# A change to a kernel

A Trainium2 kernel in Tile. Each change is traced through the code before it is run; then its result is given, and at the end why.

## The inputs

From the reference program:

~~~python
D_MODEL = 1024
BATCH = 1
SEQ = 1024
DEPTH = 2
N_ATTN_HEADS = 4
QK_NOPE_DIM = 128
QK_ROPE_DIM = 64
QK_HEAD_DIM = QK_NOPE_DIM + QK_ROPE_DIM
V_HEAD_DIM = 128
Q_RANK = 256
KV_RANK = 128
ATTN_WIDTH = N_ATTN_HEADS * V_HEAD_DIM
ROPE_THETA = 10000.0
Q_BLOCK = 128
CONV_CH = 512
CONV_WIDTH = 31
CONV_PAD = CONV_WIDTH // 2
D_MIX = ATTN_WIDTH + CONV_CH
IN_WIDTH = Q_RANK + KV_RANK + QK_ROPE_DIM + 2 * CONV_CH
N_EXPERTS = 16
CAPACITY_FACTOR = 2
EXPERT_FF = 1024
N_MOD = 6
EPS = 1e-6
DEPTH_2 = 1
HEAD_DIM = 64
D_A = D_MODEL // 4
D_B = 3 * D_MODEL // 8
D_C = 3 * D_MODEL // 8
D_MIX_2 = D_A + D_B + D_C
N_HEADS_A = D_A // HEAD_DIM
N_BLOCKS_B = D_B // HEAD_DIM
N_HEADS_C = D_C // HEAD_DIM
CHUNK = 128
CONV_B = 4
LRU_C = 8.0
LORA_W = 64
LORA_A = 64
LORA_G = 128
D_FF = 2816
CONV_FF = 3
LN_EPS = 1e-5
GN_EPS = 64e-5
P_A = 2 * D_A
P_B = 2 * D_B
P_C = 3 * D_C + LORA_W + LORA_A + LORA_G
P_IN = P_A + P_B + P_C
_first_inputs = second_inputs
_drawn_inputs = setup_inputs
def setup_inputs(seed=0):
    out = dict(first_inputs(seed))
    for name, value in second_inputs(seed + 1).items():
        if name != "x":
            out[name + "_2"] = value
    return out
def setup_inputs(seed=0):
    import zlib
    import numpy as np
    out = dict(_drawn_inputs(seed))
    spreads = {}
    factors = {'q_latent_g': 8.0,
     'q_head_g': 8.0,
     'k_head_g': 7.7,
     'conv_b': 3.987,
     'conv_norm_b': 7.432,
     'rwkv_k_k_2': 5.958,
     'rwkv_ln_w_2': 2.809,
     'rwkv_ln_b_2': 2.916}
    for name, (base, spread) in spreads.items():
        noise = np.random.default_rng([zlib.crc32(name.encode()), seed]).standard_normal(out[name].shape)
        drawn = base * np.exp(spread * noise) if base else spread * noise
        out[name] = __import__('jax').numpy.asarray(drawn.astype(out[name].dtype))
    for name, factor in factors.items():
        out[name] = (out[name] * factor).astype(out[name].dtype)
    return out
~~~

## The kernel

This version passes the check below. Parts that the changes do not touch are left out, as marked.

~~~python
import math
from contextlib import ExitStack, contextmanager
import numpy as np
import concourse.bass as bass
import concourse.tile as tile
from concourse import mybir
F32 = mybir.dt.float32
F32R = mybir.dt.float32r
I32 = mybir.dt.int32
U32 = mybir.dt.uint32
AF = mybir.ActivationFunctionType
OP = mybir.AluOpType
AX = mybir.AxisListType
PSUM = bass.MemoryType.PSUM
DRAM = bass.MemoryType.DRAM
# ... lines 16 to 18 left out
NT = 8
H = 4
# ... lines 21 to 32 left out
VOFF = {}
_o = 0
for _l in range(2):
    for _n, _c in VEC1:
        VOFF[(_n, _l)] = (_o, _c)
        _o += _c
for _n, _c in VEC2:
    VOFF[(_n, 2)] = (_o, _c)
    _o += _c
NVEC = _o
def bc(ap, axis, n):
    sh = list(ap.shape)
# ... lines 45 to 50 stand in the diff
        self.nc = tc.nc
        self.I = I
        self.out = out
        self.stop = stop
        self.dbg = dbg or {}
    @contextmanager
    def later(self, n):
        self.tc.cur_priority = self.tc.cur_priority + n
        yield
        self.tc.cur_priority = self.tc.cur_priority - n
    def vec(self, name, l, i=None, n=1):
        o, c = VOFF[(name, l)]
        if i is None:
            return self.vecs[:, o:o + c]
        return self.vecs[:, o + i:o + i + n]
    def unit(self, dt=F32, shape=None, name="u", pool=None):
        return (pool or self.up).tile(shape or [128, 1024], dt, tag="u", name=name)
    def ebuf(self, name, n, dt=F32R, shape=None):
        return self.up.tile(shape or [128, 1024], dt, tag=name, name=name, bufs=n)
    def split(self, src, hi, lo, scale=None, eng="s"):
        nc = self.nc
        if scale is None:
            if eng == "s":
                nc.scalar.activation(hi, src, AF.Copy)
            else:
                nc.vector.tensor_copy(hi, src)
            nc.vector.tensor_tensor(lo, src, hi.bitcast(F32), OP.subtract)
        else:
            if eng == "s":
                nc.scalar.activation(hi, src, AF.Copy, scale=scale)
            else:
                nc.vector.tensor_scalar(hi, src, scale, None, OP.mult)
            nc.vector.scalar_tensor_tensor(lo, src, scale, hi.bitcast(F32), OP.mult, OP.subtract)
    def raw(self, ap):
        t = self.rawp.tile([128, 2048], F32, tag="raw", name="raw")
        n = ap.shape[1]
        self.nc.sync.dma_start(t[:, :n], ap)
        return t
    def wsplit(self, src, scale=None):
        n = src.shape[1]
        wh = self.wp.tile([128, 1024], F32R, tag="wh", name="wh")
        wl = self.wp.tile([128, 1024], F32R, tag="wl", name="wl")
        self.split(src, wh[:, :n], wl[:, :n], scale)
        return wh, wl
    def stream(self, loads, ahead):
        def run():
            for load, widths in loads:
                r, o = load(), 0
                for w in widths:
                    yield self.wsplit(r[:, o:o + w])
                    o += w
        self.wit, self.wbuf, self.ahead = run(), [], ahead
    def wfill(self):
        while len(self.wbuf) < self.ahead:
            t = next(self.wit, None)
            if t is None:
                return
            self.wbuf.append(t)
    def wnext(self):
        if not self.wbuf:
            self.wbuf.append(next(self.wit))
# ... lines 112 to 114 left out
    def rsqrt(self, out, in_, scale, eps_ap):
        self.nc.scalar.activation(out, in_, AF.Sqrt, scale=scale, bias=eps_ap)
        self.nc.vector.reciprocal(out, out)
    def setup(self, ctx):
        tc, nc, I = self.tc, self.nc, self.I
        cp = self.cp = ctx.enter_context(tc.tile_pool(name="const", bufs=1))
        self.dp = ctx.enter_context(tc.tile_pool(name="dram", bufs=1, space=DRAM))
        self.vecs = cp.tile([128, NVEC], F32, name="vecs")
        nc.scalar.dma_start(self.vecs, I["vecs"])
        self.ident = cp.tile([128, 128], F32, name="ident")
        ones = self.ones = cp.tile([128, 128], F32, name="ones")
        nc.vector.memset(ones, 1.0)
        nc.gpsimd.affine_select(self.ident, ones, pattern=[[-1, 128]], compare_op=OP.is_equal, fill=0.0, base=0,
                                channel_multiplier=1)
# ... lines 129 to 156 left out
        ps = self.ps1.tile([128, 512], F32, tag="b1", name="modps")
# ... lines 158 to 167 left out
        pt = self.ps1.tile([128, 4, 128], F32, tag="b1", name="modpt")
# ... lines 169 to 179 left out
    def queue_mods(self, s, cgs):
        def run():
            for cg in cgs:
                yield from self.mods_steps(s, cg)
        self.modq = run()
    def mods_next(self, n):
        for _ in range(n):
# ... lines 187 to 199 left out
        self.sps = self.ps1.tile([128, 256], F32, tag="b1", name="ssq")
    def sum_squares(self, ps, ones, src, start, stop):
        for half in range(2):
            sq = self.mp.tile([128, 512], F32, tag="sq", name="sq", bufs=2)
# ... lines 204 to 215 left out
        prs = self.ps2.tile([128, 1024], F32, tag="b2", name="prs")
# ... lines 217 to 221 left out
        hh = [self.unit(F32R, name=f"hh{k}") for k in range(8)]
        hl = [self.unit(F32R, name=f"hl{k}") for k in range(8)]
# ... lines 224 to 233 left out
    def fmm(self, ps, wh, wl, hh, hl, start=True, stop=True, n=8):
        mm = self.nc.tensor.matmul
        for k in range(n):
            st, sp = start and k == 0, stop and k == n - 1
# ... lines 238 to 307 left out
        mm = nc.tensor.matmul
        wg, wa = w
        pg = self.ps2.tile([128, 1024], F32, tag="b2", name="pg")
        pa = self.ps2.tile([128, 1024], F32, tag="b2", name="pa")
# ... lines 312 to 322 left out
        nc.scalar.activation(t, pg, AF.Tanh, scale=0.5)
# ... lines 324 to 347 left out
            pm = self.ps1.tile([128, 512], F32, tag="b1", name="cvm")
# ... lines 349 to 353 left out
        pv = self.ps1.tile([128, 256], F32, tag="b1", name="cvv")
        for c in range(4):
            self.sum_squares(pv, self.ones512, accs[c], c == 0, c == 3)
        cr = self.ap_.tile([128, 256], F32, name="cr")
# ... lines 358 to 361 left out
            ps = self.ps1.tile([128, 256], F32, tag="b1", name="crp")
# ... lines 363 to 384 left out
        def flip(t, c):
            ts = slice(t * 128, t * 128 + 128)
            pt = self.ps1.tile([128, 512], F32, tag="b1", name="pct")
            for i in range(3):
                nc.tensor.transpose(pt[:, i * 128:(i + 1) * 128], c[:, i * 128:(i + 1) * 128], self.ident)
            for i in range(3):
                self.split(pt[:, i * 128:(i + 1) * 128], self.cTh[i][:, ts], self.cTl[i][:, ts])
# ... lines 392 to 394 left out
            ps = self.ps1.tile([128, 512], F32, tag="b1", name="pat")
# ... lines 396 to 407 left out
                junk = self.mp.tile([128, 256], F32, tag="sq", name="junk", bufs=2)
# ... lines 409 to 435 left out
        mm = nc.tensor.matmul
# ... lines 437 to 440 left out
        sq = ap_.tile([128, 2, H, 8], F32, name="ssqh")
        for t in range(NT):
            ts = slice(t * 128, t * 128 + 128)
            pq = self.ps2.tile([128, 1024], F32, tag="b2", name="pq")
# ... lines 445 to 450 left out
            junk = self.mp.tile([128, 256], F32, tag="sq", name="junk", bufs=2)
# ... lines 452 to 458 left out
                pk = self.ps1.tile([128, 512], F32, tag="b1", name="pk")
# ... lines 460 to 503 left out
            ps = self.ps1.tile([128, 512], F32, tag="b1", name="ptr")
# ... lines 505 to 518 left out
        for ps, s in self.transp([k[:, t] for t in range(8)]):
# ... lines 520 to 522 left out
        for ps, s in self.transp([krd[:, t] for t in range(8)]):
# ... lines 524 to 535 left out
        for ps, s in self.transp([self.qr[h][t // 4][:, t % 4, 0:128] for t in range(8)]):
# ... lines 537 to 539 left out
        for ps, s in self.transp([qrd[:, t].rearrange("p b c -> p (b c)") for t in range(8)]):
# ... lines 541 to 547 left out
        mm = nc.tensor.matmul
        kh, kl, kd, kdl, qh, ql, qs, vh, vl = pre
        qsl = slice(qt * 128, qt * 128 + 128)
        sc = self.ps2.tile([128, 1024], F32, tag="b2", name="sc")
# ... lines 552 to 558 left out
        st = self.mp.tile([128, 4], F32, tag="st", name="st", bufs=4)
# ... lines 560 to 563 left out
        nc.scalar.activation(p, p, AF.Copy, scale=st[:, 2:3])
# ... lines 565 to 569 left out
        pt = self.ps2.tile([128, 1024], F32, tag="b2", name="ppt")
# ... lines 571 to 578 left out
        mm = nc.tensor.matmul
        pres = [[] for _ in range(H)]
        for _ in self.head_prep(l, 0, pres[0]):
# ... lines 582 to 610 left out
                po = self.ps1.tile([128, 256], F32, tag="b1", name="po")
# ... lines 612 to 635 left out
                        ps = self.ps2.tile([128, 1024], F32, tag="b2", name="pout")
# ... lines 637 to 655 left out
        ps = self.ps1.tile([128, 16], F32, tag="b1", name="plb")
# ... lines 657 to 661 left out
        self.plog = self.ps1.tile([128, 256], F32, tag="b1", name="plog")
# ... lines 663 to 669 left out
    def load_x(self, src):
        x = [self.unit(name=f"x{k}", pool=self.xp) for k in range(8)]
        for k in range(8):
            self.nc.gpsimd.dma_start(x[k], src[:, k])
        return x
# ... lines 675 to 683 left out
    def mixer1(self, l, x, xd, rs):
        tc, nc = self.tc, self.nc
        with ExitStack() as es:
# ... lines 687 to 734 left out
            with ExitStack() as e2:
                self.ps2 = e2.enter_context(tc.tile_pool(name=f"op2_{l}", bufs=2, space=PSUM))
                self.ps1 = e2.enter_context(tc.tile_pool(name=f"op1_{l}", bufs=4, space=PSUM))
# ... lines 738 to 748 left out
        nc, mp, ps1 = self.nc, self.rp, self.ps1
# ... lines 750 to 755 left out
        pt = ps1.tile([128, 2, 4, 32], F32, tag="b1", name="plt")
# ... lines 757 to 772 left out
        pr = self.ps2.tile([128, 1024], F32, tag="b2", name="prep")
        for t in range(8):
            nc.tensor.transpose(pr[:, t * 128:(t + 1) * 128], ar[:, t].rearrange("p j e -> p (j e)"), self.ident)
        pseg = ps1.tile([128, 128], F32, tag="b1", name="pseg")
# ... lines 777 to 803 left out
            pc = ps1.tile([128, 8], F32, tag="b1", name="pcn")
# ... lines 805 to 821 left out
        gt = mp.tile([128, 128], F32, name="gt")
# ... lines 823 to 825 left out
        nc.vector.tensor_scalar(gt, seg, thr, 0.0, OP.is_gt, OP.add, accum_out=c2[:, 0:1])
        nc.vector.tensor_scalar(eq, seg, thr, 0.0, OP.is_equal, OP.add, accum_out=c2[:, 1:2])
        pc = ps1.tile([128, 2, 2], F32, tag="b1", name="pcs")
# ... lines 829 to 843 left out
        pp = ps1.tile([128, 128], F32, tag="b1", name="ppm")
# ... lines 845 to 852 left out
        ps = self.ps1.tile([128, 512], F32, tag="b1", name="ph2")
        for j in range(4):
            nc.tensor.transpose(ps[:, j * 128:(j + 1) * 128], h2[g * 4 + j][:, t * 128:(t + 1) * 128], self.ident)
        st = self.rp.tile([128, 512], F32, tag="h2t", name="h2t", bufs=4)
# ... lines 857 to 865 left out
        ps = self.ps1.tile([128, 4], F32, tag="bx", name="pidx", bufs=2)
# ... lines 867 to 886 left out
        def load(ap):
            def run():
                t = self.rawp.tile([128, 2048], F32, tag="raw", name="raww")
                self.nc.sync.dma_start(t.rearrange("p (a b) -> p a b", a=ap.shape[1]), ap)
                return t
            return run
# ... lines 893 to 902 left out
        mm = nc.tensor.matmul
        xh, xl = xin
        hh, hl = (self.ebuf(n, 1, shape=[128, 8, 128]) for n in ("hidh", "hidl"))
# ... lines 906 to 913 left out
            pgu = [self.ps1.tile([128, 512], F32, tag="b1", name=n) for n in ("pg", "pu")]
# ... lines 915 to 926 left out
            sg = self.mp.tile([128, 512], F32, tag="sq", name="sg", bufs=2)
# ... lines 928 to 935 left out
        py = self.ps2.tile([128, 1024], F32, tag="b2", name="py")
# ... lines 937 to 952 left out
        yh, yl = (self.ebuf(n, self.gs_) for n in ("yh", "yl"))
# ... lines 954 to 963 left out
                ps = self.ps1.tile([128, 512], F32, tag="b1", name="psc")
# ... lines 965 to 1009 left out
    def shift_mix(self, ps, i, name, pool=None):
        nc = self.nc
        m = self.unit(name=name, pool=pool)
        nc.scalar.activation(m, ps, AF.Copy, scale=self.omu[:, i:i + 1])
# ... lines 1014 to 1022 left out
        ps = self.ps2.tile([128, 1024], F32, tag="b2", name="pin2")
# ... lines 1024 to 1062 left out
                pr = self.ps1.tile([128, 512], F32, tag="b1", name="pr")
                nc.tensor.matmul(pr, bd[:, c], xr[:, sl], start=True, stop=True)
                nc.scalar.activation(r[:, sl], pr, AF.Sigmoid, bias=v("lru_b_a", c))
                px = self.ps1.tile([128, 512], F32, tag="b1", name="px")
# ... lines 1067 to 1080 left out
    def sgu(self, hh, hl):
# ... lines 1082 to 1102 left out
        vt = [self.unit(shape=[128, 4, 256], name="sguv") for _ in range(2)]
        st = ap_.tile([128, 8, 4], F32, name="sgust")
        for t in range(NT):
            ts = slice(t * 128, t * 128 + 128)
            ps = self.ps1.tile([128, 256], F32, tag="b1", name="psv")
# ... lines 1108 to 1118 left out
            sq = self.mp.tile([128, 256], F32, tag="sq", name="sgsq", bufs=2)
# ... lines 1120 to 1127 left out
            pm = self.ps2.tile([128, 8, 128], F32, tag="b2", name="psm")
# ... lines 1129 to 1137 left out
    def rwkv_pre(self, hh, hl):
# ... lines 1139 to 1159 left out
        for t in range(NT):
            pg = self.ps1.tile([128, 384], F32, tag="b1", name="pgt")
            nc.tensor.matmul(pg, xg[:, t * 128:(t + 1) * 128], wa2[:, 1], start=True, stop=True)
            gt = self.mp.tile([128, 384], F32, tag="nt", name="gt", bufs=2)
            nc.scalar.activation(gt, pg, AF.Copy)
            nc.gpsimd.dma_start(self.gd[:, t], gt)
        self.wkd = self.dp.tile([8, 128, 3, 5, 128], F32, name="wkd")
        st = lambda q, g, t: nc.gpsimd.dma_start(self.wkd[:, :, g, q].rearrange("c p t -> p c t"),
                                                 t.rearrange("p (c t) -> p c t", c=8))
        self.bon = self.ao.tile([128, 8, 6], F32, name="bon")
        cums = ap_.tile([128, 3, 2, 8], F32, name="cums")
        self.ec = self.ao.tile([128, 3, 8], F32, name="ec")
        late = []
        for g in range(3):
# ... lines 1174 to 1179 left out
            for half in range(2):
                sl = slice(half * 512, half * 512 + 512)
                sq = self.mp.tile([128, 512], F32, tag="sq", name="kksq", bufs=2)
                nc.scalar.activation(sq, kk[:, sl], AF.Square)
                pn = self.ps1.tile([128, 512], F32, tag="b1", name="pn")
# ... lines 1185 to 1188 left out
            for half in range(2):
                sl = slice(half * 512, half * 512 + 512)
                pz = self.ps1.tile([128, 512], F32, tag="b1", name="pz")
                nc.tensor.matmul(pz, wa2[0:64, 0, gs], xwa[0:64, sl], start=True, stop=True)
                nc.scalar.activation(lw[:, sl], pz, AF.Sigmoid, bias=v("rwkv_w0", g))
                pa = self.ps1.tile([128, 512], F32, tag="b1", name="paa")
                nc.tensor.matmul(pa, wa2[64:128, 0, gs], xwa[64:128, sl], start=True, stop=True)
                nc.scalar.activation(a[:, sl], pa, AF.Sigmoid, bias=v("rwkv_a0", g))
            vv = self.shift_mix(self.in2(4 + g * 3, hh, hl), 6 + g, "rv", self.xp)
            st(4, g, vv)
# ... lines 1199 to 1207 left out
            def bonus(g=g, kn=kn):
                pb = self.ps1.tile([128, 8, 64], F32, tag="b1", name="pbon")
                for t in range(NT):
                    nc.tensor.matmul(pb[:, t], kn[:, t * 128:(t + 1) * 128], blk[:, 32:96], start=True, stop=True)
                nc.scalar.activation(self.bon[:, :, g * 2], pb[:, :, 0], AF.Copy)
                nc.scalar.activation(self.bon[:, :, g * 2 + 1], pb[:, :, 32], AF.Copy)
            late.append(bonus)
            nc.vector.tensor_scalar(lw, lw, -math.exp(-0.5), None, OP.mult)
            cum = self.unit(shape=[128, 8, 128], name="cum")
# ... lines 1217 to 1219 left out
            nc.vector.tensor_tensor(cums[:, g, 1], cum[:, :, 127], cum[:, :, 63], OP.subtract)
            nc.vector.tensor_tensor(cum, cum, bc(cums[:, g, 0].unsqueeze(2), 2, 128), OP.subtract)
            cf = cum.rearrange("p a b -> p (a b)")
            nc.vector.tensor_tensor(lw, cf, lw, OP.subtract)
# ... lines 1224 to 1226 left out
            st(1, g, kk)
            nc.scalar.activation(lw, cf, AF.Exp)
            nc.vector.tensor_tensor(r, r, lw, OP.mult)
            st(0, g, r)
            nc.scalar.activation(lw, cf, AF.Exp, scale=-1.0)
            nc.vector.tensor_tensor(k, k, lw, OP.mult)
            st(3, g, k)
            nc.vector.tensor_tensor(a, a, lw, OP.mult)
            st(2, g, a)
            nc.vector.tensor_tensor(self.ec[:, g, 0:7], cums[:, g, 1, 0:7], cums[:, g, 0, 1:8], OP.add)
            nc.scalar.activation(self.ec[:, g, 0:7], self.ec[:, g, 0:7], AF.Exp)
        return late
    def wkv(self):
        nc, ap_ = self.nc, self.ap_
        mm = nc.tensor.matmul
        wk = self.wk
        lm = ap_.tile([128, 1, 128], mybir.dt.uint8, name="lmask")
        lf = wk.tile([128, 128], F32, tag="wsq", name="lmf")
        nc.scalar.dma_start(lf, self.I["lmask"])
        nc.vector.tensor_copy(lm[:, 0], lf)
        cm = ap_.tile([128, 4, 128], F32, name="cmask")
        nc.vector.memset(cm, 1.0)
        for i in range(4):
            nc.gpsimd.affine_select(cm[:, i], cm[:, i], pattern=[[1, 128]], compare_op=OP.is_ge, fill=0.0,
                                    base=-(i % 2), channel_multiplier=-1)
        i2 = ap_.tile([128, 64], F32, name="i2")
        nc.vector.tensor_tensor(i2, self.ident[:, 0:64], self.ident[:, 64:128], OP.add)
        i16 = ap_.tile([48, 16, 16], F32, name="i16")
        nc.vector.memset(i16, 1.0)
        nc.gpsimd.affine_select(i16, i16, pattern=[[1, 16], [-1, 16]], compare_op=OP.is_equal, fill=0.0, base=0,
                                channel_multiplier=0)
        lnr = ap_.tile([128, 2, 6, 64], F32, name="lnr")
# ... lines 1259 to 1268 stand in the diff
        nc.gpsimd.memset(z, 0.0)
# ... lines 1270 to 1453 stand in the diff
            pool = lambda n, b, **kw: es.enter_context(tc.tile_pool(name=f"b2{n}", bufs=b, **kw))
            self.mp = pool("mp", 1)
            self.ao = pool("ao", 1)
            self.in2_raw = None
            with ExitStack() as e2:
                self.up = e2.enter_context(tc.tile_pool(name="b2u", bufs=24))
                self.ps2 = e2.enter_context(tc.tile_pool(name="b2ps2", bufs=3, space=PSUM))
                self.ps1 = e2.enter_context(tc.tile_pool(name="b2ps1", bufs=2, space=PSUM))
                self.ap_ = e2.enter_context(tc.tile_pool(name="b2ap", bufs=1))
# ... lines 1463 to 1506 stand in the diff
        nc = self.nc
        w = n * 128
        for q in range(8 // mper):
            r = self.raw(self.I[f"w_out_2{part}"][q])
            for j in range(mper):
                m = q * mper + j
                wh, wl = self.wsplit(r[:, j * w:(j + 1) * w])
                ps = self.ps2.tile([128, 1024], F32, tag="b2", name="po2")
                self.fmm(ps, wh, wl, hh, hl, n=n)
                nc.vector.scalar_tensor_tensor(x[m], ps, self.gate(2, 0, m), x[m], OP.mult, OP.add)
                if part:
                    self.ssq_add(x[m], m)
    def ffn(self, x, rs):
        tc, nc = self.tc, self.nc
        with ExitStack() as es:
            pool = lambda n, b, **kw: es.enter_context(tc.tile_pool(name=f"f{n}", bufs=b, **kw))
            self.ps2 = pool("ps2_", 3, space=PSUM)
# ... lines 1524 to 1526 left out
            self.up = pool("u", 29)
            hh, hl = self.norm_split(x, rs, 2, 1)
            o, _ = VOFF[("ffn_conv_w", 2)]
            c0 = 0
            for gi, n in enumerate((6, 6, 5, 5)):
                hid = []
                for c in range(c0, c0 + n):
                    r = self.raw(self.I["ffn_up"][c])
                    wg = self.wsplit(r[:, 0:1024])
                    pg = self.ps2.tile([128, 1024], F32, tag="b2", name="pfg")
                    self.fmm(pg, wg[0], wg[1], hh, hl)
                    wv = self.wsplit(r[:, 1024:2048])
                    pv = self.ps2.tile([128, 1024], F32, tag="b2", name="pfv")
# ... lines 1540 to 1542 left out
                    nc.scalar.activation(a, pg, AF.Identity, scale=cw[:, 2:3], bias=self.vec("ffn_conv_b", 2, c))
# ... lines 1544 to 1548 left out
                    h, l_ = self.unit(F32R, name="fh"), self.unit(F32R, name="fl")
                    self.split(a, h, l_)
                    hid.append((h, l_))
# ... lines 1552 to 1554 left out
                src = self.I["ffn_dnA"][gi] if n == 6 else self.I["ffn_dnB"][gi - 2]
                w = n * 128
                for q in range(4):
                    r = self.raw(src[q])
                    for j in range(2):
                        m = q * 2 + j
                        wh, wl = self.wsplit(r[:, j * w:(j + 1) * w])
                        ps = self.ps2.tile([128, 1024], F32, tag="b2", name="pfd")
# ... lines 1563 to 1569 left out
    def final(self, x, rs):
        tc, nc = self.tc, self.nc
        with ExitStack() as es:
            self.ps2 = es.enter_context(tc.tile_pool(name="fin2", bufs=1, space=PSUM))
# ... lines 1574 to 1579 left out
def body(tc, I, out, stop=None, dbg=None):
    nc = tc.nc
    with ExitStack() as ctx:
        K = Body(tc, I, out, stop, dbg)
        K.setup(ctx)
        K.xp = ctx.enter_context(tc.tile_pool(name="xp", bufs=8))
        xd = I["x"]
# ... lines 1587 to 1593 left out
        if "b2" not in K.dbg:
            for l in range(2):
# ... lines 1596 to 1601 left out
                if l == 0:
                    xd = K.store_x(x, "xs0")
        else:
            with ExitStack() as es:
                K.ps1 = es.enter_context(tc.tile_pool(name="tp", bufs=4, space=PSUM))
                K.mp = es.enter_context(tc.tile_pool(name="tm", bufs=1))
# ... lines 1608 to 1620 left out
def host(inp):
    A = lambda a: np.ascontiguousarray(a)
    X = {}
# ... lines 1624 to 1668 left out
        X[n] = A(inp[n])
# ... lines 1670 to 1672 left out
    X["em"] = np.concatenate([same, same & (pj[:, None] < pj[None, :]), pj[:, None] == np.arange(8)[None, :]],
                             axis=1).astype(np.float32)
    J = {n[:-2]: np.asarray(v)[0] for n, v in inp.items() if n.endswith("_2") and n not in ("c_2", "norm_final_2")}
# ... lines 1676 to 1698 left out
    wo = J["w_out"].reshape(8, 128, 8, 128)
# ... lines 1700 to 1706 left out
def kernel(**inputs):
# ... lines 1708 to 1710 left out
    X = host(inp)
    nc = _bacc.Bacc("TRN2", target_bir_lowering=False, num_devices=1)
    arrays, I = {}, {}
    for n, a in X.items():
        arrays[f"in_{n}"] = a
        I[n] = nc.dram_tensor(f"in_{n}", a.shape, mybir.dt.from_np(a.dtype), kind="ExternalInput").ap()
# ... lines 1717 to 1724 left out
~~~

## The check

Each version is built for the chip and then run in the instruction-level simulator with its race detector on. The run must end, and the outputs must be finite and agree with the reference within bounds. A version can fail by a data race, a semaphore race, a deadlock, NaN or inf, wrong values, a read of memory that it has not written, or a refusal by the build. The simulator fills memory that was never written with NaN and refuses most reads of bytes that still belong to an earlier tile. Tile gives a tile its slot at its first write; tiles of one tag take their slots in the order in which the code first writes them, while other ready work may be reordered; a deadlock over slots is found when the kernel is built.

## Change 1, to the kernel above

~~~diff
--- before.py
+++ after.py
@@ -45,6 +45,7 @@
     sh[axis] = n
     return ap.broadcast_to(sh)
 AHEAD = 4
+LATE = 200
 class Body:
     def __init__(self, tc, I, out, stop=None, dbg=None):
         self.tc = tc
@@ -1259,10 +1260,9 @@
         nc.scalar.dma_start(lnr.rearrange("p a b c -> p (a b c)"), bc(self.I["rwkv_ln"], 0, 128))
         eps = ap_.tile([128, 1], F32, name="gneps")
         nc.vector.memset(eps, 64e-5)
-        full = lambda d: d[0:128 * 768].rearrange("(p h t) -> p h t", h=6, t=128)
-        diag = lambda d, h: (d.rearrange("(b r) -> b r", r=16 * 768 + 16)[:, 0:16 * 768]
-                             .rearrange("b (s h t) -> b s h t", h=6, t=128)[:, :, h, 0:16])
-        scr = lambda n: self.dp.tile([8 * (16 * 768 + 16)], F32, name=n)
+        full = lambda d: d.rearrange("(h r) -> h r", h=6)[:, 0:128 * 128].rearrange("h (p t) -> p h t", t=128)
+        diag = lambda d: d.rearrange("(n r) -> n r", n=48)[:, 0:16 * 128].rearrange("n (s t) -> n s t", t=128)[:, :, 0:16]
+        scr = lambda n: self.dp.tile([48 * (16 * 128 + 16)], F32, name=n)
         ld = [scr(f"wl{i}") for i in range(2)]
         td = [[scr(f"wt{j}{i}") for i in range(2)] for j in range(2)]
         z = self.unit(shape=[128, 6, 128], name="z", pool=self.xp)
@@ -1270,184 +1270,215 @@
         for j in range(2):
             for i in range(2):
                 nc.gpsimd.dma_start(full(td[j][i]), z)
-        yh = [self.yp.tile([128, 1024], F32R, tag="u", name="ych") for _ in range(3)]
-        yl = [self.yp.tile([128, 1024], F32R, tag="u", name="ycl") for _ in range(3)]
         V = [dict() for _ in range(NT)]
         hs = lambda h: (h // 2, slice((h % 2) * 64, (h % 2) * 64 + 64))
-        def front(c):
+        def load(c):
             d = V[c]
-            ci = d["ci"] = wk.tile([128, 3, 5, 128], F32, tag="ci", name="ci", bufs=3)
+            ci = d["ci"] = wk.tile([128, 3, 5, 128], F32, tag="ci", name="ci", bufs=2)
             nc.sync.dma_start(ci, self.wkd[c])
-            la = d["la"] = wk.tile([128, 6, 4, 128], F32, tag="la", name="la", bufs=4)
-            for h in range(6):
+            d["la"] = wk.tile([128, 6, 4, 128], F32, tag="la", name="la", bufs=5)
+        def products(c, heads):
+            d = V[c]
+            ci, la = d["ci"], d["la"]
+            for h in heads:
                 g, rows = hs(h)
                 ps = self.ps1.tile([128, 4, 128], F32, tag="b1", name="pla")
                 rp = ci[rows, g, 0:2]
                 mm(ps[:, 0:2], ci[rows, g, 2], rp, start=True, stop=True)
                 mm(ps[:, 2:4], ci[rows, g, 3], rp, start=True, stop=True)
                 nc.vector.tensor_tensor(la[:, h], ps, cm, OP.mult)
-                if h % 2:
-                    yield
-            nc.sync.dma_start(full(ld[c % 2]), la[:, :, 1])
-            px = d["px"] = wk.tile([128, 6, 128], F32, tag="px", name="px", bufs=3)
-            for n in ("bt", "kt", "vt"):
-                d[n] = wk.tile([128, 6, 64], F32, tag=n, name=n, bufs=4)
-            for i, dst in enumerate((px[:, :, 0:64], d["bt"], d["kt"], d["vt"])):
+            if heads[-1] == 5:
+                nc.sync.dma_start(full(ld[c % 2]), la[:, :, 1])
+        def rows_of(c, which):
+            d = V[c]
+            if not which[0]:
+                d["px"] = wk.tile([128, 6, 128], F32, tag="px", name="px", bufs=4)
+                for n in ("bt", "kt", "vt"):
+                    d[n] = wk.tile([128, 6, 64], F32, tag=n, name=n, bufs=5)
+            for i in which:
+                dst = (d["px"][:, :, 0:64], d["bt"], d["kt"], d["vt"])[i]
                 ps = self.ps1.tile([128, 384], F32, tag="b1", name="ptk")
                 for g in range(3):
-                    nc.tensor.transpose(ps[:, g * 128:(g + 1) * 128], ci[:, g, 1 + i], self.ident)
+                    nc.tensor.transpose(ps[:, g * 128:(g + 1) * 128], d["ci"][:, g, 1 + i], self.ident)
                 nc.scalar.activation(dst, ps.rearrange("p (a b) -> p a b", a=6), AF.Copy)
-                if i % 2:
-                    yield
         def base(c):
             d = V[c]
             bk = wk.tile([48, 16, 16], F32, tag="bk", name="bk", bufs=2)
-            for h in range(6):
-                nc.sync.dma_start(bk[8 * h:8 * h + 8], diag(ld[c % 2], h))
+            nc.sync.dma_start(bk, diag(ld[c % 2]))
             q = wk.tile([48, 16, 16], F32, tag="bq", name="bq", bufs=2)
-            nc.scalar.activation(q, i16, AF.Copy)
-            yield
+            nc.gpsimd.tensor_copy(q, i16)
             tmp = wk.tile([48, 16, 16], F32, tag="btmp", name="btmp", bufs=1)
             for i in range(1, 16):
                 nc.vector.tensor_tensor(tmp[:, 0:i, 0:i], q[:, 0:i, 0:i], bc(bk[:, 0:i, i].unsqueeze(1), 1, i), OP.mult)
                 nc.vector.tensor_reduce(q[:, 0:i, i], tmp[:, 0:i, 0:i], axis=AX.X, op=OP.add, negate=True)
-                if i % 4 == 3:
-                    yield
             t = wk.tile([48, 16, 16], F32, tag="bt16", name="bt16", bufs=2)
             nc.scalar.activation(t, q.rearrange("p a b -> p b a"), AF.Copy)
             for j, src in enumerate((t, q)):
-                for h in range(6):
-                    nc.sync.dma_start(diag(td[j][c % 2], h), src[8 * h:8 * h + 8])
-                x = self.unit(shape=[128, 6, 128], name="TQ", pool=self.xp)
+                nc.sync.dma_start(diag(td[j][c % 2]), src)
+            for j in range(2):
+                x = d["TQ"[j]] = self.unit(shape=[128, 6, 128], name="TQ", pool=self.xp)
                 nc.sync.dma_start(x, full(td[j][c % 2]))
-                d["TQ"[j]] = x
-        def middle(c):
+        def left(c):
             d = V[c]
-            la, T, Q, px = d["la"], d["T"], d["Q"], d["px"]
-            for lv in (4, 5):
-                p1 = self.ps2.tile([128, 6, 128], F32, tag="b2", name="px1")
-                for h in range(6):
-                    mm(p1[:, h], la[:, h, 1], T[:, h], start=True, stop=True)
-                X = self.unit(shape=[128, 6, 128], name="X", pool=self.xp)
-                nc.scalar.activation(X, p1, AF.Copy, scale=-1.0)
-                yield
-                p2 = self.ps2.tile([128, 6, 128], F32, tag="b2", name="px2")
-                for h in range(6):
-                    mm(p2[:, h], Q[:, h], X[:, h], start=True, stop=True)
-                if lv == 4:
-                    nc.vector.copy_predicated(T, bc(lm[:, 0:1], 1, 6), p2)
-                else:
-                    for o in (0, 64):
-                        nc.vector.tensor_copy(T[o + 32:o + 64, :, o:o + 32], p2[o + 32:o + 64, :, o:o + 32])
-                yield
-                p3 = self.ps2.tile([128, 6, 128], F32, tag="b2", name="px3")
-                for h in range(6):
-                    nc.tensor.transpose(p3[:, h], T[:, h], self.ident)
-                nc.scalar.activation(Q, p3, AF.Copy)
-                yield
-            lo, hi = slice(0, 64), slice(64, 128)
+            p1 = self.ps2.tile([128, 6, 128], F32, tag="b2", name="px1")
+            for h in range(6):
+                mm(p1[:, h], d["la"][:, h, 1], d["T"][:, h], start=True, stop=True)
+            X = d["X"] = self.unit(shape=[128, 6, 128], name="X", pool=self.xp)
+            nc.scalar.activation(X, p1, AF.Copy, scale=-1.0)
+        def right(c, lv):
+            d = V[c]
+            T = d["T"]
+            p2 = self.ps2.tile([128, 6, 128], F32, tag="b2", name="px2")
+            for h in range(6):
+                mm(p2[:, h], d["Q"][:, h], d["X"][:, h], start=True, stop=True)
+            if lv == 4:
+                nc.vector.copy_predicated(T, bc(lm[:, 0:1], 1, 6), p2)
+            else:
+                for o in (0, 64):
+                    nc.vector.tensor_copy(T[o + 32:o + 64, :, o:o + 32], p2[o + 32:o + 64, :, o:o + 32])
+        def flip(c):
+            d = V[c]
+            p3 = self.ps2.tile([128, 6, 128], F32, tag="b2", name="px3")
+            for h in range(6):
+                nc.tensor.transpose(p3[:, h], d["T"][:, h], self.ident)
+            nc.scalar.activation(d["Q"], p3, AF.Copy)
+        lo, hi = slice(0, 64), slice(64, 128)
+        def left6(c):
+            d = V[c]
             p1 = self.ps1.tile([128, 6, 64], F32, tag="b1", name="px1")
             for h in range(6):
-                mm(p1[hi, h], la[lo, h, 1, hi], T[lo, h, lo], start=True, stop=True)
-            X = self.unit(shape=[128, 6, 128], name="X", pool=self.xp)
+                mm(p1[hi, h], d["la"][lo, h, 1, hi], d["T"][lo, h, lo], start=True, stop=True)
+            X = d["X"] = self.unit(shape=[128, 6, 128], name="X", pool=self.xp)
             nc.scalar.activation(X[hi, :, lo], p1[hi], AF.Copy, scale=-1.0)
+        def right6(c):
+            d = V[c]
+            p3 = self.ps1.tile([128, 6, 64], F32, tag="b1", name="px3")
+            for h in range(6):
+                mm(p3[lo, h], d["X"][hi, h, lo], d["Q"][hi, h, hi], start=True, stop=True)
+            nc.scalar.activation(d["Q"][lo, :, hi], p3[lo], AF.Copy)
+        def bv(c):
+            d = V[c]
             ps = self.ps1.tile([128, 6, 64], F32, tag="b1", name="pbv")
             for h in range(6):
-                mm(ps[:, h], la[:, h, 3], d["vt"][:, h], start=True, stop=True)
-            nc.scalar.activation(px[:, :, 64:128], ps, AF.Copy)
-            yield
-            p3 = self.ps1.tile([128, 6, 64], F32, tag="b1", name="px3")
-            for h in range(6):
-                mm(p3[lo, h], X[hi, h, lo], Q[hi, h, hi], start=True, stop=True)
-            nc.scalar.activation(Q[lo, :, hi], p3[lo], AF.Copy)
-            yield
+                mm(ps[:, h], d["la"][:, h, 3], d["vt"][:, h], start=True, stop=True)
+            nc.scalar.activation(d["px"][:, :, 64:128], ps, AF.Copy)
+        def solve(c):
+            d = V[c]
             p4 = self.ps2.tile([128, 6, 128], F32, tag="b2", name="pu")
             for h in range(6):
-                mm(p4[:, h], Q[:, h], px[:, h], start=True, stop=True)
-            pp = wk.tile([128, 6, 64], F32, tag="pp", name="pp")
+                mm(p4[:, h], d["Q"][:, h], d["px"][:, h], start=True, stop=True)
+            pp = d["pp"] = wk.tile([128, 6, 64], F32, tag="pp", name="pp")
             nu = d["nu"] = wk.tile([128, 6, 64], F32, tag="nu", name="nu")
             nc.scalar.activation(pp, p4[:, :, 0:64], AF.Copy)
-            nc.vector.tensor_scalar(nu, p4[:, :, 64:128], -1.0, None, OP.mult)
-            yield
+            nc.scalar.activation(nu, p4[:, :, 64:128], AF.Copy, scale=-1.0)
+        def again(c):
             if c:
-                Rn = d["Rn"] = wk.tile([128, 3, 128], F32, tag="Rn", name="Rn")
-                Mn = d["Mn"] = wk.tile([128, 3, 64], F32, tag="Mn", name="Mn")
-                for g in range(3):
-                    p5 = self.ps1.tile([128, 192], F32, tag="b1", name="p5")
-                    for j in range(2):
-                        h = g * 2 + j
-                        rows = slice(j * 64, j * 64 + 64)
-                        mm(p5[rows, 0:128], pp[:, h], la[:, h, 0], start=True, stop=True)
-                        mm(p5[rows, 128:192], pp[:, h], d["bt"][:, h], start=True, stop=True)
-                    nc.vector.tensor_tensor(Rn[:, g], d["ci"][:, g, 0], p5[:, 0:128], OP.subtract)
-                    nc.vector.tensor_tensor(Mn[:, g], i2, p5[:, 128:192], OP.subtract)
-                yield
+                cr = V[c]["cr"] = wk.tile([128, 3, 128], F32, tag="cr", name="cr", bufs=2)
+                nc.sync.dma_start(cr, self.wkd[c][:, :, 0])
+        def carry(c):
+            d = V[c]
+            if not c:
+                return
+            Rn = d["Rn"] = wk.tile([128, 3, 128], F32, tag="Rn", name="Rn")
+            Mn = d["Mn"] = wk.tile([128, 3, 64], F32, tag="Mn", name="Mn")
+            for g in range(3):
+                p5 = self.ps1.tile([128, 192], F32, tag="b1", name="p5")
+                for j in range(2):
+                    h = g * 2 + j
+                    rows = slice(j * 64, j * 64 + 64)
+                    mm(p5[rows, 0:128], d["pp"][:, h], d["la"][:, h, 0], start=True, stop=True)
+                    mm(p5[rows, 128:192], d["pp"][:, h], d["bt"][:, h], start=True, stop=True)
+                nc.vector.tensor_tensor(Mn[:, g], i2, p5[:, 128:192], OP.subtract)
+                nc.vector.tensor_tensor(Rn[:, g], d["cr"][:, g], p5[:, 0:128], OP.subtract)
         def state(c):
             d = V[c]
+            if c == NT - 1:
+                return
             G = V[c - 1]["G"] if c else None
-            vt, nu, la = d["vt"], d["nu"], d["la"]
-            if c < NT - 1:
-                pz = self.ps1.tile([128, 3, 64], F32, tag="b1", name="pwz")
-                for g in range(3):
-                    for j in range(2):
-                        h = g * 2 + j
-                        rows = slice(j * 64, j * 64 + 64)
-                        mm(pz[rows, g], d["kt"][:, h], vt[:, h], start=True, stop=False)
-                        mm(pz[rows, g], d["bt"][:, h], nu[:, h], start=False, stop=(c == 0))
-                        if c:
-                            mm(pz[rows, g], d["Mn"][rows, g], G[rows, g], start=False, stop=True)
-                G1 = d["G"] = wk.tile([128, 3, 64], F32, tag="G", name="G")
-                nc.vector.tensor_tensor(G1, pz, bc(self.ec[:, :, c:c + 1], 2, 64), OP.mult)
-            yield
-            po = [self.ps1.tile([128, 3, 64], F32, tag="b1", name=f"pwo{j}") for j in range(2)]
-            for h in range(6):
-                g, rows = hs(h)
-                j = h % 2
-                mm(po[j][:, g], la[:, h, 2], vt[:, h], start=True, stop=False)
-                mm(po[j][:, g], la[:, h, 0], nu[:, h], start=False, stop=(c == 0))
+            pz = self.ps1.tile([128, 3, 64], F32, tag="b1", name="pwz")
+            for g in range(3):
+                for j in range(2):
+                    h = g * 2 + j
+                    rows = slice(j * 64, j * 64 + 64)
+                    mm(pz[rows, g], d["kt"][:, h], d["vt"][:, h], start=True, stop=False)
+                    mm(pz[rows, g], d["bt"][:, h], d["nu"][:, h], start=False, stop=(c == 0))
+                    if c:
+                        mm(pz[rows, g], d["Mn"][rows, g], G[rows, g], start=False, stop=True)
+            G1 = d["G"] = wk.tile([128, 3, 64], F32, tag="G", name="G", bufs=3)
+            nc.vector.tensor_tensor(G1, pz, bc(self.ec[:, :, c:c + 1], 2, 64), OP.mult)
+        def readout(c, j):
+            d = V[c]
+            po = self.ps1.tile([128, 3, 64], F32, tag="b1", name=f"pwo{j}")
+            rows = slice(j * 64, j * 64 + 64)
+            for g in range(3):
+                h = g * 2 + j
+                mm(po[:, g], d["la"][:, h, 2], d["vt"][:, h], start=True, stop=False)
+                mm(po[:, g], d["la"][:, h, 0], d["nu"][:, h], start=False, stop=(c == 0))
                 if c:
-                    mm(po[j][:, g], d["Rn"][rows, g], G[rows, g], start=False, stop=True)
+                    mm(po[:, g], d["Rn"][rows, g], V[c - 1]["G"][rows, g], start=False, stop=True)
+            if not j:
+                d["st"] = wk.tile([128, 4, 6], F32, tag="gst", name="gst")
+                d["o"] = wk.tile([128, 6, 64], F32, tag="wo", name="wo")
+            mu = d["st"][:, 0].rearrange("p (g j) -> p j g", j=2)[:, j]
+            nc.vector.reduce_sum(mu, po, axis=AX.X)
+            nc.vector.tensor_scalar(mu, mu, 1.0 / 64, None, OP.mult)
+            nc.vector.tensor_tensor(d["o"].rearrange("p (g j) v -> p j g v", j=2)[:, j], po, bc(mu.unsqueeze(2), 2, 64),
+                                    OP.subtract)
+        def norm(c):
+            d = V[c]
+            o, st = d["o"], d["st"]
             gt = wk.tile([128, 6, 64], F32, tag="gt", name="gtc")
             nc.sync.dma_start(gt.rearrange("p a b -> p (a b)"), self.gd[:, c])
-            st = wk.tile([128, 4, 6], F32, tag="gst", name="gst")
-            o = wk.tile([128, 6, 64], F32, tag="wo", name="wo")
-            for j in range(2):
-                mu = st[:, 0].rearrange("p (g j) -> p j g", j=2)[:, j]
-                nc.vector.reduce_sum(mu, po[j], axis=AX.X)
-                nc.vector.tensor_scalar(mu, mu, 1.0 / 64, None, OP.mult)
-                nc.vector.tensor_tensor(o.rearrange("p (g j) v -> p j g v", j=2)[:, j], po[j], bc(mu.unsqueeze(2), 2, 64),
-                                        OP.subtract)
-            yield
             sq = wk.tile([128, 6, 64], F32, tag="wsq", name="wsq")
             nc.scalar.activation(sq, o, AF.Square)
             nc.vector.reduce_sum(st[:, 1], sq, axis=AX.X)
             self.rsqrt(st[:, 2], st[:, 1], 1.0 / 64, eps)
+            bo = wk.tile([128, 6, 64], F32, tag="wbo", name="wbo")
+            eng = nc.gpsimd
+            eng.tensor_tensor(bo, d["vt"], bc(self.bon[:, c].unsqueeze(2), 2, 64), OP.mult)
+            eng.tensor_tensor(bo, bo, lnr[:, 1], OP.add)
             nc.vector.tensor_tensor(o, o, bc(st[:, 2].unsqueeze(2), 2, 64), OP.mult)
-            yield
-            nc.vector.tensor_tensor(o, o, lnr[:, 0], OP.mult)
-            nc.vector.tensor_tensor(sq, vt, bc(self.bon[:, c].unsqueeze(2), 2, 64), OP.mult)
-            nc.vector.tensor_tensor(o, o, lnr[:, 1], OP.add)
-            yield
-            nc.vector.tensor_tensor(o, o, sq, OP.add)
-            nc.vector.tensor_tensor(o, o, gt, OP.mult)
-            yield
+            eng.tensor_tensor(o, o, lnr[:, 0], OP.mult)
+            eng.tensor_tensor(o, o, bo, OP.add)
+            eng.tensor_tensor(o, o, gt, OP.mult)
+        def finish(c):
             cs = slice(c * 128, c * 128 + 128)
             ps = self.ps1.tile([128, 384], F32, tag="b1", name="pyt")
-            of = o.rearrange("p a b -> p (a b)")
+            of = V[c]["o"].rearrange("p a b -> p (a b)")
             for g in range(3):
                 nc.tensor.transpose(ps[:, g * 128:(g + 1) * 128], of[:, g * 128:(g + 1) * 128], self.ident)
-            for g in range(3):
-                self.split(ps[:, g * 128:(g + 1) * 128], yh[g][:, cs], yl[g][:, cs])
-        def weave(*gens):
-            gens = [g for g in gens if g is not None]
-            while gens:
-                for g in list(gens):
-                    if next(g, self) is self:
-                        gens.remove(g)
-        ok = lambda c: 0 <= c < NT
-        for s in range(-2, NT + 1):
-            weave(*[f(c) if ok(c) else None for f, c in ((middle, s), (front, s + 2), (state, s - 1), (base, s + 1))])
-        return yh, yl
+            yo = wk.tile([128, 3, 128], F32, tag="yo", name="yo")
+            nc.scalar.activation(yo, ps.rearrange("p (a b) -> p a b", a=3), AF.Copy)
+            nc.gpsimd.dma_start(self.yd[:, 5:8, cs], yo)
+        def run(f, c, *args):
+            if 0 <= c < NT:
+                f(c, *args)
+        for s in range(-4, NT + 2):
+            run(load, s + 4)
+            run(again, s)
+            run(left, s)
+            run(base, s + 2)
+            run(state, s - 1)
+            run(products, s + 3, (0, 1))
+            run(right, s, 4)
+            run(products, s + 3, (2,))
+            run(flip, s)
+            run(products, s + 3, (3,))
+            run(left, s)
+            run(readout, s - 1, 0)
+            run(right, s, 5)
+            run(products, s + 3, (4, 5))
+            run(flip, s)
+            run(readout, s - 1, 1)
+            run(left6, s)
+            run(bv, s)
+            run(rows_of, s + 3, (0, 1))
+            run(right6, s)
+            run(rows_of, s + 3, (2, 3))
+            run(solve, s)
+            run(finish, s - 2)
+            run(norm, s - 1)
+            run(carry, s)
     def mixer2(self, x, rs):
         tc, nc = self.tc, self.nc
         with ExitStack() as es:
@@ -1463,44 +1494,40 @@
                 self.wpools(e2, "b2i", raw=2, w=3)
                 hh, hl = self.norm_split(x, rs, 2, 0)
                 xd = self.store_x(x, "xs2")
-                self.yd = self.dp.tile([128, 5, 1024], F32, name="yd")
+                self.yd = self.dp.tile([128, 8, 1024], F32, name="yd")
                 late = self.rwkv_pre(hh, hl)
                 self.sgu(hh, hl)
                 for f in late:
                     f()
                 self.lru(hh, hl)
-            self.yp = pool("y", 6)
             with ExitStack() as e2:
                 self.ps2 = e2.enter_context(tc.tile_pool(name="wkps2", bufs=2, space=PSUM))
                 self.ps1 = e2.enter_context(tc.tile_pool(name="wkps1", bufs=4, space=PSUM))
                 self.wk = e2.enter_context(tc.tile_pool(name="wk", bufs=2))
                 self.ap_ = e2.enter_context(tc.tile_pool(name="wkc", bufs=1))
-                yc = self.wkv()
+                self.wkv()
             with ExitStack() as e2:
                 self.ps2 = e2.enter_context(tc.tile_pool(name="b2ops2", bufs=3, space=PSUM))
                 self.ps1 = e2.enter_context(tc.tile_pool(name="b2ops1", bufs=2, space=PSUM))
                 self.wpools(e2, "b2o")
-                self.up = e2.enter_context(tc.tile_pool(name="b2v", bufs=13))
-                yab = [[], []]
-                for i in range(5):
+                self.up = e2.enter_context(tc.tile_pool(name="b2v", bufs=19))
+                hh, hl = [], []
+                for i in range(8):
+                    if i == 5:
+                        x = self.load_x(xd)
                     y = self.unit(name="yab")
                     nc.sync.dma_start(y, self.yd[:, i])
-                    if self.stop in ("ya", "yb") and (i < 2) == (self.stop == "ya"):
-                        nc.sync.dma_start(self.out[:, i if i < 2 else i - 2], y)
+                    if self.stop in ("ya", "yb", "yc") and {"ya": i < 2, "yb": 1 < i < 5, "yc": i > 4}[self.stop]:
+                        nc.sync.dma_start(self.out[:, i if i < 2 else i - 2 if i < 5 else i - 5], y)
                     h, l_ = self.unit(F32R, name="yabh"), self.unit(F32R, name="yabl")
                     self.split(y, h, l_)
-                    yab[0].append(h)
-                    yab[1].append(l_)
-                x = self.load_x(xd)
+                    hh.append(h)
+                    hl.append(l_)
                 if self.stop in ("ya", "yb", "yc"):
-                    if self.stop == "yc":
-                        for g in range(3):
-                            nc.sync.dma_start(self.out[:, g], yc[0][g].bitcast(F32))
-                            nc.sync.dma_start(self.out[:, 3 + g], yc[1][g].bitcast(F32))
                     return None, None
                 self.ssq_begin()
-                self.out2(0, 5, 2, yab[0], yab[1], x)
-                self.out2(1, 3, 4, yc[0], yc[1], x)
+                self.out2(0, 5, 2, hh[:5], hl[:5], x)
+                self.out2(1, 3, 4, hh[5:], hl[5:], x)
                 rs = self.ssq_end()
         return x, rs
     def out2(self, part, n, mper, hh, hl, x):
~~~

### Trace

1. The hunks, in order.
- `LATE = 200`: a new module constant; no printed line uses it.
- `full`, `diag`, `scr`: DRAM scratch `wl0/1`, `wt00..11` re-laid head-major, 48*(16*128+16) elements each.
- `yh`/`yl` go; `front` splits into `load`, `products` and `rows_of`. Tags: `ci` 3→2, `la` 4→5, `px` 3→4, `bt/kt/vt` 4→5.
- `base`: one DMA replaces six for `bk` and for each `td`; `q` is seeded by `nc.gpsimd.tensor_copy`.
- `middle` splits into `left`, `right`, `flip`, `left6`, `right6`, `bv`, `solve`, `again`, `carry`. `nu` moves to ScalarE; new tag `cr`.
- `state` splits into `state`, `readout`, `norm`, `finish`. `G` has 3 bufs; new tags `wbo` and `yo`; GpSimd arithmetic; output goes to `yd[:, 5:8, cs]`.
- A fixed schedule with s from -4 to 9 replaces `weave`.
- `mixer2`: `yd` has 8 rows, pool `y` goes, `b2v` 13→19, all eight y tiles are reloaded and split.

2. Scratch layout. The size is 48*2064 = 99072. `full` uses head stride 99072/6 = 16512 and takes 16384 of it. `diag` has n = 8h+b at offset n*2064 = h*16512 + b*2048 + b*16. Element (s,t) is therefore row 16b+s, column 16b+t of head h. For b=7 the last element is 14448+1920+15 = 16383, inside the head. Partition order 8h+b equals the old `bk[8 * h:8 * h + 8]`. Could `full(td)` read unwritten gap bytes? It reads exactly the 6×16384 elements that `nc.gpsimd.dma_start(full(td[j][i]), z)` wrote, and `diag` stays inside them. Closed.

3. Scratch reuse. At s, `base(s+2)` reads `ld[(s+2)%2]`, and later `products(s+3,(4,5))` writes `ld[(s+3)%2]`, the other buffer. The `td` buffer of chunk c is rewritten by `base(c+2)`, two steps after `full(td)` was read. These are tile accesses and their WAR edges are tracked. `"TQ"[j]` pairs T with `t` and Q with `q`, as before.

4. First trips. s=-4: `load(0)` only. s=-3: `load(1)`, `products(0)`, `rows_of(0)`. s=-2: `base(0)` reads `ld[0]`, complete because heads[-1]==5 issued the store at s=-3. s=0: `left(0)` finds `T`; `again(0)` and `carry(0)` do nothing. s=1: `state(0)` writes `G`, `readout(0,*)` skips `Rn`. s=2: `state(1)` reads `V[0]["G"]` and `Mn` from `carry(1)`, run at s=1. Last: s=8 gives `state(7)`, which returns, and `readout(7)` with `V[6]["G"]` and `Rn(7)`; s=9 gives `finish(7)`. Every chunk passes every function once, and no key is read before it is set.

5. Does the five-slot `la` suffice? First write is in `products(c,(0,1))` at s=c-3; last read is `readout(c,1)` at s=c+1. At step s the live ones are s-1, s, s+1, s+2, s+3, so five. Chunk s-2 was last read in step s-1. Closed exactly. The `tile()` call in `load` takes no slot, and first writes stay in chunk order.

6. `ci` with two slots: `load(s+4)` writes while `ci(s+3)` is in use; `ci(s+2)` was last read by `rows_of(s+2,(2,3))` in step s-1. The old late read `d["ci"][:, g, 0]` in `carry` would break this. It now reads `d["cr"][:, g]`, loaded from `self.wkd[c][:, :, 0]`, shape [128,3,128], the same quantity q=0. Closed.

7. `px`, four slots: written at s=c-3 by `rows_of`, last read in `solve(c)`; live s..s+3, four. `vt`, five slots: written by `rows_of(s+3,(2,3))` while `norm(s-1)` still needs `vt(s-1)`; live s-1..s+3, five. `bt` and `kt` end in `state(s-1)`, earlier. `nu`: s-1 ends at `readout(s-1,1)`, before `solve(s)`.

8. `wo`, two slots: `readout(s-1,0)` writes first while `o(s-2)` waits for `finish(s-2)` near the end of the step. Two are live, and o(s-3) ended at step s-1. `G`: two live against three. `gst`, `gt`, `wsq`, `wbo`, `yo`, `cr`, `Rn`, `Mn`, `pp`: at most two each. Closed.

9. `xp`, eight slots of tag `u`: at `base(s+2)` the live tiles are T,Q for s and s+1 plus X from `left(s)`, five, and the new pair makes seven. The second X comes after `right(s,4)` consumed the first: again seven. The third is the same. `z` ends at its four stores. The count never exceeds eight. Since first writes of a tag follow code order and every release precedes the need in code order, no cycle over slots forms.

10. PSUM. `ps2` has 2×4 KiB and `ps1` 4×2 KiB, unchanged at 16 KiB. Each `b1` tile is drained inside the function that creates it. `readout` opens `po[:, g]` groups one after another; a later start clears bits, not data, and each group is already closed. Could the zero region hurt `pz`? The groups for j=0 and j=1 lie in different quadrants and run sequentially to stop, so no.

11. SBUF in the wkv phase, bytes per partition for `wk`. Old: 23040+49152+9216+18432+7168+3072+3072+3072+1536+1536+3072+192+3072+3072 = 128704, plus `y` 24576 = 153280. New: 15360+61440+12288+23040+7168+3072+3072+3072+1536+3072+2304+192+3072+3072+3072+3072+3072 = 150976. That is 2304 smaller. Last phase: 13+6 slots became 19. Equal.

12. New operands. GpSimd reads and writes `bo`, `o`, `vt`, `bon`, `lnr`, `gt`, `q`, `i16`, all SBUF; the Trainium skill (PSUM page) forbids GpSimd only PSUM. All are same-partition operations starting at partition 0, so the stale-read hazard between Q7 cores, which needs another core's partitions, does not arise. `nu` on ScalarE reads PSUM `p4`, which is allowed. VectorE in `readout` and `carry` has one PSUM input each.

13. Arithmetic. Old: ((o·r·w)+b+vt·bon)·g. New: `bo` = vt·bon + b, then (o·r·w + bo)·g. It is the same up to rounding. The order left, right 4, flip, left, right 5, flip, left6, right6, solve matches the old `middle`. `bv` fills `px[:, :, 64:128]` before `solve`. `X[hi, :, lo]` is the only part written and the only part read.

14. Output path. `finish` writes `yd[:, 5:8, cs]` from `yo` [128,3,128] for c=0..7, covering rows 5..7 in full. Rows 0..4 are written in `sgu` and `lru`, in left-out lines that the widening does not renumber. The reload `nc.sync.dma_start(y, self.yd[:, i])` follows in code on a tracked DRAM tile. The slots of `b2v` at i=7: 14 held, plus y, h and l, is 17 of 19. At `ssq_begin` 16 are held and three are spare, as before (10 of 13). `load_x` takes eight `xp` slots, all wkv users being earlier in code.

15. Weighing. No fault was found. Among the tightest places are `la` and `vt` with exactly five live of five, and the riskiest new access is the `Rn` input after `ci` shrank to two slots. The latter is closed by `nc.sync.dma_start(cr, self.wkd[c][:, :, 0])`. The strided `diag` view closes by the 16383 bound. The remaining risk is in left-out lines. The forecast is a pass.

Verdict before the run: it passes the check (chance of passing: 88 in 100).

### Result

The version passed the check.

## Why change 1 passed

A near version was refused by the build:

~~~text
ValueError: Not enough space for pool "wkc" with 6.40625 kb per partition, max_allocated=0 in MemoryType.SB. There was 3.15625 kb per partition left
  Pool allocated at kernel.py:1504
  line 1746, in kernel: body(tc, I, out)
  line 1609, in body: with ExitStack() as ctx:
~~~

From that version to this one (the hunks that bear on the fault; 2 others are left out):

~~~diff
--- before.py
+++ after.py
@@ -1271,16 +1271,11 @@
             for i in range(2):
                 nc.gpsimd.dma_start(full(td[j][i]), z)
-        yh = [self.yp.tile([128, 1024], F32R, tag="u", name="ych") for _ in range(3)]
-        yl = [self.yp.tile([128, 1024], F32R, tag="u", name="ycl") for _ in range(3)]
         V = [dict() for _ in range(NT)]
         hs = lambda h: (h // 2, slice((h % 2) * 64, (h % 2) * 64 + 64))
         def load(c):
             d = V[c]
-            ci = d["ci"] = wk.tile([128, 3, 5, 128], F32, tag="ci", name="ci", bufs=3)
+            ci = d["ci"] = wk.tile([128, 3, 5, 128], F32, tag="ci", name="ci", bufs=2)
             nc.sync.dma_start(ci, self.wkd[c])
-            d["la"] = wk.tile([128, 6, 4, 128], F32, tag="la", name="la", bufs=4)
-            d["px"] = wk.tile([128, 6, 128], F32, tag="px", name="px", bufs=3)
-            for n in ("bt", "kt", "vt"):
-                d[n] = wk.tile([128, 6, 64], F32, tag=n, name=n, bufs=4)
+            d["la"] = wk.tile([128, 6, 4, 128], F32, tag="la", name="la", bufs=5)
         def products(c, heads):
             d = V[c]
@@ -1297,4 +1292,8 @@
         def rows_of(c, which):
             d = V[c]
+            if not which[0]:
+                d["px"] = wk.tile([128, 6, 128], F32, tag="px", name="px", bufs=4)
+                for n in ("bt", "kt", "vt"):
+                    d[n] = wk.tile([128, 6, 64], F32, tag=n, name=n, bufs=5)
             for i in which:
                 dst = (d["px"][:, :, 0:64], d["bt"], d["kt"], d["vt"])[i]
@@ -1373,4 +1372,8 @@
             nc.scalar.activation(pp, p4[:, :, 0:64], AF.Copy)
             nc.scalar.activation(nu, p4[:, :, 64:128], AF.Copy, scale=-1.0)
+        def again(c):
+            if c:
+                cr = V[c]["cr"] = wk.tile([128, 3, 128], F32, tag="cr", name="cr", bufs=2)
+                nc.sync.dma_start(cr, self.wkd[c][:, :, 0])
         def carry(c):
             d = V[c]
@@ -1387,5 +1390,5 @@
                     mm(p5[rows, 128:192], d["pp"][:, h], d["bt"][:, h], start=True, stop=True)
                 nc.vector.tensor_tensor(Mn[:, g], i2, p5[:, 128:192], OP.subtract)
-                nc.vector.tensor_tensor(Rn[:, g], d["ci"][:, g, 0], p5[:, 0:128], OP.subtract)
+                nc.vector.tensor_tensor(Rn[:, g], d["cr"][:, g], p5[:, 0:128], OP.subtract)
         def state(c):
             d = V[c]
@@ -1445,35 +1448,36 @@
             for g in range(3):
                 nc.tensor.transpose(ps[:, g * 128:(g + 1) * 128], of[:, g * 128:(g + 1) * 128], self.ident)
-            for g in range(3):
-                self.split(ps[:, g * 128:(g + 1) * 128], yh[g][:, cs], yl[g][:, cs])
+            yo = wk.tile([128, 3, 128], F32, tag="yo", name="yo")
+            nc.scalar.activation(yo, ps.rearrange("p (a b) -> p a b", a=3), AF.Copy)
+            nc.gpsimd.dma_start(self.yd[:, 5:8, cs], yo)
         def run(f, c, *args):
             if 0 <= c < NT:
                 f(c, *args)
-        for s in range(-2, NT + 2):
-            run(load, s + 2)
+        for s in range(-4, NT + 2):
+            run(load, s + 4)
+            run(again, s)
             run(left, s)
+            run(base, s + 2)
             run(state, s - 1)
+            run(products, s + 3, (0, 1))
             run(right, s, 4)
-            run(products, s + 2, (0, 1))
+            run(products, s + 3, (2,))
             run(flip, s)
+            run(products, s + 3, (3,))
             run(left, s)
             run(readout, s - 1, 0)
             run(right, s, 5)
-            run(products, s + 2, (2, 3))
+            run(products, s + 3, (4, 5))
             run(flip, s)
+            run(readout, s - 1, 1)
             run(left6, s)
             run(bv, s)
-            run(rows_of, s + 2, (0, 1))
+            run(rows_of, s + 3, (0, 1))
             run(right6, s)
-            run(readout, s - 1, 1)
+            run(rows_of, s + 3, (2, 3))
             run(solve, s)
-            run(products, s + 2, (4, 5))
-            run(rows_of, s + 2, (2, 3))
             run(finish, s - 2)
+            run(norm, s - 1)
             run(carry, s)
-            with self.later(LATE):
-                run(base, s + 2)
-                run(norm, s - 1)
-        return yh, yl
     def mixer2(self, x, rs):
         tc, nc = self.tc, self.nc
@@ -1497,5 +1501,4 @@
                     f()
                 self.lru(hh, hl)
-            self.yp = pool("y", 6)
             with ExitStack() as e2:
                 self.ps2 = e2.enter_context(tc.tile_pool(name="wkps2", bufs=2, space=PSUM))
~~~

The easiest place to break was SBUF space in the wkv phase, where the margin is small. The near version still opened `self.yp = pool("y", 6)`, 24576 bytes per partition held through `wkv`. It already had the third `G` buffer (768 bytes) and `wbo` (3072 bytes). The build stopped at `wkc`: 6.40625 KiB wanted, 3.15625 left, so 3328 bytes short. The printed `ap_` tiles of `wkv` do add up to 6560 bytes, with the 4 bytes of `eps` padded to 32.

This version drops `y` and takes `ci` from 3 to 2 buffers, freeing 24576 + 7680 bytes. It spends 12288 (`la`), 3072 (`px`), 4608 (`bt`, `kt`, `vt`), 3072 (`cr`) and 3072 (`yo`). The net is 6144 bytes less, so `wkc` fits with 2816 to spare.

Dropping `y` is sound because `nc.gpsimd.dma_start(self.yd[:, 5:8, cs], yo)` carries the result through DRAM and the last phase reloads it. Two `ci` buffers are sound because `carry` reads `d["cr"]`, reloaded from `self.wkd[c][:, :, 0]`, not the long-gone `ci`.

The deciding rule comes from the message and code: pools open together must fit per partition.

The trace in hindsight. Step 11 decided the space question. Its sums recount to 153280 and 150976 bytes, 2304 below a kernel that fits, and this agrees with the 2816 spare derived from the near version's message. Steps 5 to 7 close the buffer counts and the `ci` to `cr` move.

One false step: step 4 says "Every chunk passes every function once". `left`, `right`, `flip`, `readout` and `rows_of` run twice per chunk and `products` four times; step 13 has the solve order right.

Step 14 rests on left-out lines for rows 0 to 4 of `yd`. The pass settles that doubt and the slot doubts for the simulator; the chip was not run.

To carry over. When a schedule is deepened by adding buffers, sum every pool open at the same time against the version that fits, and check that each buffer cut or pool removed has its late reads served from another copy.
